# A change to a kernel

A Trainium2 kernel in Tile for eight cores. Each change is traced through the code before it is run; then its result is given, and at the end why.

## The inputs

From the reference program:

~~~python
D_MODEL = 2048
BATCH = 1
SEQ = 256
DEPTH = 1
CHUNK = 64
H_A = 8
DK_A = 128
DV_A = 128
D_A = H_A * DK_A
H_B = 8
DH_B = 128
D_B = H_B * DH_B
N_PAST_CHUNKS = 8
BAND = N_PAST_CHUNKS + 1
REL_FUTURE = CHUNK - 1
REL_PAST = 2 * CHUNK - 1
N_REL = REL_FUTURE + REL_PAST + 1
D_FF = -(-8 * D_MODEL // (3 * 256)) * 256
N_IN = 4 * D_A + 3 * D_B + 2 * D_MODEL
EPS = 1e-6
N_MIXERS = 3
EXPAND = 2
D_INNER = EXPAND * D_MODEL
CHUNK_2 = 128
A_GROUPS = 8
A_GROUP_DIM = D_INNER // A_GROUPS
B_GROUPS = 8
B_GROUP_DIM = D_INNER // B_GROUPS
POOL_WINDOWS = (2, 4, 8, 16)
C_GROUPS = len(POOL_WINDOWS)
C_GROUP_DIM = D_INNER // C_GROUPS
_drawn_inputs = setup_float32
def setup_float32(seed=0):
    out = dict(first_inputs(seed))
    for name, value in second_inputs(seed + 1).items():
        if name != "x":
            out[name + "_2"] = value
    return out
def setup_float32(seed=0):
    import zlib
    import numpy as np
    out = dict(_drawn_inputs(seed))
    spreads = {}
    factors = {'b_gate': 8.0,
     'norm_mix': 5.113,
     'norm_ffn': 15.246,
     'hgrn_lb_logits': 2.679,
     'hgrn_out_gain': 7.382,
     'q_gain': 8.0,
     'k_gain': 8.0,
     'rel_bias': 22.373,
     'a_v_gain_2': 59.624,
     'a_norm_2': 8.0,
     'a_b_s_2': 8.0}
    for name, (base, spread) in spreads.items():
        noise = np.random.default_rng([zlib.crc32(name.encode()), seed]).standard_normal(out[name].shape)
        drawn = base * np.exp(spread * noise) if base else spread * noise
        out[name] = __import__('jax').numpy.asarray(drawn.astype(out[name].dtype))
    for name, factor in factors.items():
        out[name] = (out[name] * factor).astype(out[name].dtype)
    return out
def setup_inputs():
    return {k: jnp.asarray(v).astype(jnp.bfloat16) for k, v in setup_float32(0).items()}
~~~

## The kernel

This version passes the check below. Parts that the changes do not touch are left out, as marked.

~~~python
from contextlib import ExitStack
import numpy as np
import concourse.bass as bass
from concourse import mybir
BF = mybir.dt.bfloat16
F32 = mybir.dt.float32
AF = mybir.ActivationFunctionType
OP = mybir.AluOpType
AX = mybir.AxisListType
ALL = ("core_a", "core_b", "hbm")
EPS = 1e-6
D = 2048
NL = 8
# ... lines 14 to 31 left out
def kernel(tc, ins, outs):
    nc = tc.nc
    groups = [list(range(8))]
    V, S, T, G = nc.vector, nc.scalar, nc.tensor, nc.gpsimd
    pid = nc.sync.partition_id()
    ET = mybir.EngineType
    with ExitStack() as es0:
        def pool(name, bufs=1, kind="sb", **kw):
            f = {"sb": tc.sbuf_pool, "ps": tc.psum_pool}[kind]
            return es0.enter_context(f(name=name, bufs=bufs, **kw))
        cp = pool("const")
# ... lines 43 to 46 left out
        mp = pool("tmp", 2)
# ... lines 48 to 58 left out
        def b4(name, shape=(8, 256)):
            t = b4p.tile([128, 2064], BF, name=name, tag="b4")
            return shaped(t[:, 0:int(np.prod(shape))], shape)
        def acc():
            return accp.tile([128, 512], F32, name="acc", tag="acc")
        def acc2():
            return accp2.tile([128, 512], F32, name="acc2", tag="acc2")
        def tpf():
            return tpp.tile([128, 512], F32, name="tpf", tag="tp")
        def tpb():
            return tpp.tile([128, 1024], BF, name="tpb", tag="tp")
        dst = [dstp.tile([128, 2064], BF, name=f"dst{i}") for i in range(6)]
        vall = [dstp.tile([128, 8, 2], BF, name=f"vall{h}") for h in range(2)]
        def dview(i, shape):
            return shaped(dst[i][:, 0:int(np.prod(shape))], shape)
        cc = es0.enter_context(tc.collective(replica_groups=groups, shared_outs=[d[:] for d in dst + vall], sems=16))
        cursor = [0]
        def exchange(dst_, src, a2a=False):
            sem = cc.sems[cursor[0]]
            cursor[0] += 1
            if a2a:
                n = cc.remote_dma_broadcast_einops(dst_, src, remote_sem=sem, rearrange="R p S f -> S p R f")
            else:
                n = cc.remote_dma_broadcast_einops(dst_, src, remote_sem=sem, repeat="R p f -> S p R f")
            cc.wait_inc(sem, n, acquire=[dst_])
        pending, issued = [], []
        DEPTH = 3
        def gate(ins_):
            pending.append(ins_)
        def dep(d, on):
            tc.add_manual_dep(d.ins, on.ins.name,
                              mybir.DependencyInfo(mybir.DependencyClass.Sync, mybir.DependencyReason.DATA),
                              reason="order")
        def wdma(limit=True, **kw):
            d = nc.sync.dma_start(**kw)
            while pending:
                dep(d, pending.pop())
            return d
        def wtile(shape):
            t = wp.tile([128, 2048], BF, name="w", tag="w")
            return shaped(t[:, 0:int(np.prod(shape))], shape)
# ... lines 100 to 102 left out
        S.dma_start(out=gm16[:], in_=ins["norm_mix"][0, :].rearrange("(j p) -> j p", p=128))
        x_sb = []
        for h in range(2):
            t = b4(f"x{h}", (D,))
            n = 4 if h == 0 else 2
            for i in range(n):
                sl = slice(i * D // n, (i + 1) * D // n)
                wdma(out=t[:, sl], in_=ins["x"][0, h * 128:(h + 1) * 128, sl])
            x_sb.append(t)
# ... lines 112 to 119 stand in the diff
        cst = cp.tile([128, 19 * 128], BF, name="cst")
        ident = cst[:, 0:128]
        anti = cst[:, 128:256]
        suf = cst[:, 256:384]
        lev = cst[:, 384:384 + NL * 128]
        mask = cst[:, 384 + NL * 128:384 + 2 * NL * 128]
        lev3 = lev.rearrange("p (a b) -> p a b", a=NL)
        mask3 = mask.rearrange("p (a b) -> p a b", a=NL)
        identf = cp.tile([128, 128], F32, name="identf")
# ... lines 129 to 139 left out
        def bc_load(ap_, n, name):
            t = cp.tile([128, n], BF, name=name)
            G.dma_start(out=t[:], in_=ap_.partition_broadcast(128))
            return t
        def col_load(ap_, k, name):
            t = cp.tile([128, k], BF, name=name)
            with nc.allow_non_contiguous_dma("small"):
                G.dma_start(out=t[:], in_=ap_.rearrange("(j p) -> p j", p=128))
            f = cp.tile([128, k], F32, name=name + "f")
            return f, t
# ... lines 150 to 161 left out
        G.memset(tb, 0.0)
        for l in range(7):
            hh = 64 >> l
            G.memset(tb[:, l, :].rearrange("p (a b c) -> p a b c", b=2, c=hh)[:, :, 1, :], 1.0)
        nhalf = cp.tile([128, 2], F32, name="nhalf")
        G.memset(nhalf[:], -0.5)
        epst = cp.tile([128, 1], F32, name="epst")
# ... lines 169 to 194 stand in the diff
                wdma(out=bgt[:, 2 * sgm:2 * sgm + 2],
                     in_=ins["b_gate"][0, bass.ds(pid * 256 + sgm * 2048, 256)].rearrange("(j p) -> p j", p=128))
        w_g = ins["w_in"][0, :, 7168:11264].rearrange("(j p) (s c) -> p j s c", p=128, c=2048)
        ds_ = []
        for q in range(4):
            t = wtile((4, 2, 256))
            for sgm in range(2):
                d = wdma(out=t[:, :, sgm, :], in_=w_g[:, q * 4:q * 4 + 4, sgm, bass.ds(pid * 256, 256)])
# ... lines 203 to 208 left out
        wdma(out=xm[:], in_=ins["x"][0, :, bass.ds(pid * 256, 256)].rearrange("(h p) c -> p h c", p=128))
        wP = []
        for nm in ("w_proj_a", "w_proj_b"):
# ... lines 212 to 216 left out
        wO, wf, wFO, wAI, wAO = [], [], [], {}, []
# ... lines 218 to 226 left out
        def load_wf(pc, qs_):
            if len(wf) <= pc:
                wf.append([])
            n = FW[pc]
            for q in qs_:
                t = wtile((4, 2, n))
                for g in range(2):
                    d = wdma(out=t[:, :, g, :], in_=w_f[:, q * 4:q * 4 + 4, g, bass.ds(pid * 704 + pc * 256, n)])
                    if g == 0:
                        limited(d)
                slot(d)
                wf[pc].append(t)
        def load_FO(ks_):
            for k in ks_:
                t = wtile((2048,))
                kn = 128 if k < 5 else 64
# ... lines 243 to 247 left out
        def load_AI(sgm, qs_=range(4)):
            wAI.setdefault(sgm, [])
            for q in qs_:
                t = wtile((4, 512))
                d = wdma(out=t, in_=w_a[:, q * 4:q * 4 + 4, sgm, bass.ds(pid * 512, 512)])
                limited(d)
                slot(d)
                wAI[sgm].append(t)
# ... lines 256 to 265 left out
        def rsqrt_act(out, mean):
            S.activation(out, mean, AF.Ln, bias=epst[:])
            S.activation(out, out, AF.Exp, scale=-0.5)
        def hilo(out, src):
            V.tensor_copy(out[:, 0:1], src)
            V.tensor_tensor(out[:, 1:2], src, out[:, 0:1], op=OP.subtract)
        S.preload_act_table_set("natural_log_exp_and_others")
        hT = ap.tile([128, 16, 256], BF, name="hT")
        gmixf = cp.tile([128, 16], F32, name="gmixf")
# ... lines 275 to 281 stand in the diff
                for jj in range(4):
                    j = j4 * 4 + jj
                    T.transpose(ps[:, jj * 128:(jj + 1) * 128], x_sb[h][:, j * 128:(j + 1) * 128], ident)
                V.tensor_tensor(hT[:, j4 * 4:j4 * 4 + 4, h * 128:(h + 1) * 128],
                                ps[:, 0:512].rearrange("p (a b) -> p a b", a=4),
                                gmixf[:, j4 * 4:j4 * 4 + 4].unsqueeze(2).to_broadcast([128, 4, 128]), op=OP.mult)
            junk = b4("junk", (D,))
            ss = mp.tile([128, 1], F32, name="ssx")
# ... lines 290 to 303 left out
        V.reciprocal(mx[:], mx[:])
        V.tensor_tensor(lb[:], e01[:, 0, :], mx[:], op=OP.mult)
        V.tensor_scalar(lb[:], lb[:], 1e-30, None, op0=OP.max)
        V.tensor_tensor(omlh[:], e01[:, 1, :], mx[:], op=OP.mult)
        V.tensor_scalar(omlh[:], omlh[:], 0.5, None, op0=OP.mult)
        for h in range(2):
            a = cp.tile([128, 1], F32, name=f"hrx{h}")
# ... lines 311 to 316 stand in the diff
        V.tensor_scalar(lev3[:, 7, :], dF[:], 0.0, None, op0=OP.is_ge)
        V.tensor_tensor(tb, tb, lev3[:, 7:8, :].to_broadcast([128, 7, 128]), op=OP.is_equal)
        for l in range(7):
            V.scalar_tensor_tensor(lev3[:, l, :], xF[:], float(64 >> l), tb[:, l, :], op0=OP.is_lt, op1=OP.mult)
        V.scalar_tensor_tensor(dF[:], dF[:], 0.0, xF[:], op0=OP.is_gt, op1=OP.mult)
        for l in range(7):
            V.tensor_scalar(tb[:, l, :], dF[:], float(64 >> l), None, op0=OP.is_ge)
        V.tensor_copy(mask3[:, 0, :], tb[:, 0, :])
        V.tensor_tensor(mask3[:, 1:7, :], tb[:, 1:7, :], tb[:, 0:6, :], op=OP.subtract)
        V.tensor_copy(mask3[:, 7, :], ident)
# ... lines 327 to 333 stand in the diff
        G.tensor_scalar(qkg[:], qkg[:], 128.0 ** -0.5, None, op0=OP.mult)
        G.memset(brev[0:64, 0:64], -1e30)
        dg = mp.tile([128, 2, 128], F32, name="dg", bufs=1)
        for h in range(2):
            G.tensor_scalar(dg[:, h, :], identf[:], rx[h][:], None, op0=OP.mult)
        def proj_q(pss, w, n, q):
            for h in range(2):
                for jj in range(4):
                    j = q * 4 + jj
                    T.matmul(pss[h][:, 0:n], lhsT=hT[:, j, h * 128:(h + 1) * 128], rhs=w[q][:, jj, :, :],
# ... lines 344 to 350 stand in the diff
        lh = mp.tile([128, 2, 2, 128], BF, name="lh", tag="u3")
        kk = mp.tile([128, 2, 128], BF, name="kk", bufs=1)
        qs = mp.tile([128, 2, 128], BF, name="qs", bufs=1)
        gs = mp.tile([128, 2, 128], F32, name="gs", tag="u2")
        vv = mp.tile([128, 2, 128], BF, name="vv", bufs=1)
        for h in range(2):
# ... lines 357 to 382 stand in the diff
            T.transpose(ps[:, h * 256:h * 256 + 128], kk[:, h, :], ident)
            T.transpose(ps[:, h * 256 + 128:h * 256 + 256], qs[:, h, :], ident)
        V.tensor_copy(kqT[:], ps[:, 0:512].rearrange("p (h a b) -> p h a b", h=2, a=2))
        E = [mp.tile([128, NL, 128], BF, name="E", tag="t2a") for _ in range(2)]
# ... lines 387 to 413 stand in the diff
            for l in range(b2 * 4, b2 * 4 + 4):
                o = sps[:, (l - b2 * 4) * 128:(l - b2 * 4 + 1) * 128]
                if l < 7:
                    T.matmul(o, lhsT=kt[h][:, l, :], rhs=qt[h][:, l, :], start=True, stop=True)
                else:
                    T.matmul(o, lhsT=kqT[:, h, 0, :], rhs=kqT[:, h, 1, :], start=True, stop=True)
# ... lines 420 to 451 stand in the diff
        for h in range(2):
            for i in range(2):
# ... lines 454 to 484 stand in the diff
            for h in range(2):
                T.transpose(ps[:, h * 128:(h + 1) * 128], y[:, h, :], ident)
            e = V.tensor_copy(msg[:], ps[:, 0:256].rearrange("p (a b) -> p a b", a=2))
# ... lines 488 to 537 stand in the diff
            for r in range(8):
                T.matmul(psm[:, blk * 256:(blk + 1) * 256], lhsT=wP[0][:, r, blk * 128:(blk + 1) * 128],
                         rhs=yaall[:, r, :, :], start=(r == 0), stop=(r == 7))
        V.scalar_tensor_tensor(mA[:], gT[:, 0:2, :], 1.0, psm[:].rearrange("p (a b) -> p a b", a=2), op0=OP.add, op1=OP.mult)
        mall, xall, x2all = [None] * 2, [None] * 2, [None] * 2
        mmsg = [ap.tile([128, 2, 128], BF, name=f"mmsg{h}") for h in range(2)]
        x1 = [ap.tile([128, 2, 128], F32, name=f"x1T{h}") for h in range(2)]
        xmsg = [ap.tile([128, 258], BF, name=f"xmsg{h}") for h in range(2)]
        ymsg2 = [ap.tile([128, 258], BF, name=f"ymsgb{h}") for h in range(2)]
        x2 = [ap.tile([128, 2, 128], F32, name=f"x2T{h}") for h in range(2)]
        def merge(h):
            hs = slice(h * 128, (h + 1) * 128)
            ps = acc()
            for blk in range(2):
                for r in range(8):
                    T.matmul(ps[:, blk * 128:(blk + 1) * 128], lhsT=wP[1][:, r, blk * 128:(blk + 1) * 128],
                             rhs=yball[:, r, h, :], start=(r == 0), stop=(r == 7))
            m = mp.tile([128, 2, 128], F32, name="mrg", tag="u4")
            V.scalar_tensor_tensor(m[:], gT[:, 2:4, hs], 1.0, ps[:, 0:256].rearrange("p (a b) -> p a b", a=2),
                                   op0=OP.add, op1=OP.mult)
            e = V.tensor_tensor(mmsg[h][:], m[:], mA[:, :, hs], op=OP.add)
# ... lines 559 to 570 stand in the diff
        V.tensor_copy(wsT[:], ps[:, 0:128])
        def send_x(h, xT, gain, msg, dst_, di):
            sq = mp.tile([128, 2, 128], BF, name="sq")
            S.activation(sq[:], xT[:], AF.Square, scale=D ** -0.5)
            V.tensor_tensor(msg[h][:, 0:256].rearrange("p (a b) -> p a b", a=2), xT[:],
                            gain[:].unsqueeze(2).to_broadcast([128, 2, 128]), op=OP.mult)
            sp = tpf()
            for blk in range(2):
                T.matmul(sp[:, 0:1], lhsT=sq[:, blk, :], rhs=onesb[:], start=(blk == 0), stop=(blk == 1))
            V.tensor_copy(msg[h][:, 256:257], sp[:, 0:1])
            e = V.tensor_tensor(msg[h][:, 257:258], sp[:, 0:1], msg[h][:, 256:257], op=OP.subtract)
            dst_[h] = dview(di, (8, 258))
            exchange(dst_[h], msg[h][:])
            return e
        def outp(h):
            ps = tpf()
            for blk in range(2):
                o = ps[:, blk * 128:(blk + 1) * 128]
                T.matmul(o, lhsT=xm[:, h, blk * 128:(blk + 1) * 128], rhs=ident2[:], start=True, stop=False)
                for j in range(16):
# ... lines 591 to 608 stand in the diff
            r = mp.tile([128, 1], F32, name=name)
            rsqrt(r[:], s_[:])
            return r
        part, rcv = [None] * 2, [None] * 2
        actT = [ap.tile([128, 6, 128], BF, name=f"actT{h}") for h in range(2)]
        rff = [None, None]
        def ffn_in(h, pc):
            if pc == 0:
                rff[h] = rstd_all(xall[h], "r1")
            n = FW[pc]
            ps = acc()
            for j in range(16):
                T.matmul(ps[:, 0:2 * n], lhsT=xall[h][:, j // 2, (j % 2) * 128:(j % 2) * 128 + 128],
# ... lines 622 to 628 stand in the diff
            n = FW[pc]
            ps = tpb()
            T.transpose(ps[:, 0:128], act[:, 0:128], ident)
            T.transpose(ps[0:n - 128, 128:256], act[:, 128:n], ident)
            if n == 256:
                V.tensor_copy(actT[h][:, 2 * pc:2 * pc + 2, :], ps[:, 0:256].rearrange("p (a b) -> p a b", a=2))
# ... lines 635 to 660 stand in the diff
                for r in range(8):
                    T.matmul(ps[:, blk * 128:(blk + 1) * 128], lhsT=rcv[h][:, r, blk * 128:(blk + 1) * 128], rhs=ident,
                             start=(r == 0), stop=(r == 7))
            V.tensor_tensor(x2[h][:], ps[:, 0:256].rearrange("p (a b) -> p a b", a=2), x1[h][:], op=OP.add)
# ... lines 665 to 683 stand in the diff
            vss = mp.tile([128, 1], F32, name="vss")
            S.activation(jk[:], v_[:], AF.Square, scale=4096.0 ** -0.5, accum_out=vss[:])
            hilo(vmsg[h][:], vss[:])
            exchange(vall[h][:], vmsg[h][:])
# ... lines 688 to 712 stand in the diff
        def a_t(h, y):
            ps = tpb()
            for i in range(4):
# ... lines 716 to 745 stand in the diff
        a1 = ffn_in(0, 1)
        ffn_t(1, 0, b0)
        b1 = ffn_in(1, 1)
# ... lines 749 to 782 stand in the diff
~~~

## The check

Each version is built for the chip and then run in the instruction-level simulator with its race detector on. The run must end, and the outputs must be finite and agree with the reference within bounds. A version can fail by a data race, a semaphore race, a deadlock, NaN or inf, wrong values, a read of memory that it has not written, or a refusal by the build. The simulator fills memory that was never written with NaN and refuses most reads of bytes that still belong to an earlier tile. Tile gives a tile its slot at its first write; tiles of one tag take their slots in the order in which the code first writes them, while other ready work may be reordered; a deadlock over slots is found when the kernel is built.

## Change 1, to the kernel above

~~~diff
--- before.py
+++ after.py
@@ -112,8 +112,8 @@
         w_in = ins["w_in"][0, :, :].rearrange("(j p) (s c) -> p j s c", p=128, c=1024)
         wA, wB, wG = [], [], []
         for q in range(4):
-            t = wtile((4, 4, 128))
-            for sgm in range(4):
+            t = wtile((4, 3, 128))
+            for sgm in range(3):
                 wdma(out=t[:, :, sgm, :], in_=w_in[:, q * 4:q * 4 + 4, sgm, bass.ds(pid * 128, 128)])
             wA.append(t)
         I32 = mybir.dt.int32
@@ -169,26 +169,24 @@
         G.memset(epst[:], EPS)
         onesf = cp.tile([128, 128], F32, name="onesf")
         G.memset(onesf[:], 1.0)
+        one1 = cp.tile([128, 1], F32, name="one1")
+        G.memset(one1[:], 1.0)
         onesb = cp.tile([128, 1], BF, name="onesb")
         G.memset(onesb[:], 1.0)
         gout = bc_load(ins["hgrn_out_gain"][0, :], 128, "gout")
         qg, qgb = col_load(ins["q_gain"][0, :], 1, "qg")
         kg, kgb = col_load(ins["k_gain"][0, :], 1, "kg")
-        gffn, gffnb = col_load(ins["norm_ffn"][0, :], 2, "gffn")
         brev = cp.tile([128, 256], BF, name="brev")
         e_ap = ext[0:1, 0:256]
         G.dma_start(out=brev[:], in_=bass.AP(tensor=e_ap.tensor, offset=e_ap.offset, ap=[[1, 128], [1, 256]]))
-        gan, ganb = col_load(ins["a_norm_2"][0, :], 2, "gan")
-        bs, bsb = col_load(ins["a_b_s_2"][0, 0, :], 1, "bs")
-        ws = cp.tile([128, 128], BF, name="ws")
-        G.dma_start(out=ws[:], in_=ins["a_w_s_2"][0, 0, :, :])
-        vgain = bc_load(ins["a_v_gain_2"][0, :], 512, "vgain")
-        fnorm = bc_load(ins["final_norm_2"][:], 256, "fnorm")
         for q in range(4):
             t = wtile((4, 3, 128))
             for sgm in range(3):
                 wdma(out=t[:, :, sgm, :], in_=w_in[:, q * 4:q * 4 + 4, 4 + sgm, bass.ds(pid * 128, 128)])
             wB.append(t)
+        wS = wtile((16, 128))
+        for q in range(2):
+            wdma(out=wS[:, q * 8:q * 8 + 8, :], in_=w_in[:, q * 8:q * 8 + 8, 3, bass.ds(pid * 128, 128)])
         bgt = cp.tile([128, 4], BF, name="bgt")
         with nc.allow_non_contiguous_dma("small"):
             for sgm in range(2):
@@ -275,7 +273,7 @@
         ps = tpb()
         T.transpose(ps[:, 0:16], gm16[:], ident[0:16, 0:16])
         V.tensor_copy(gmixf[:], ps[:, 0:16])
-        rx, hrx, rxs = [], [], []
+        rx, hrx, rxs, nrx = [], [], [], []
         for h in range(2):
             for j4 in range(4):
                 ps = tpb()
@@ -311,6 +309,7 @@
             b = cp.tile([128, 1], F32, name=f"rxs{h}")
             V.tensor_scalar(a[:], rx[h][:], 0.5, None, op0=OP.mult)
             V.tensor_scalar(b[:], rx[h][:], 128.0 ** -0.5, None, op0=OP.mult)
+            nrx.append(cp.tile([128, 1], F32, name=f"nrx{h}"))
             hrx.append(a)
             rxs.append(b)
         V.tensor_scalar(suf, dF[:], 0.0, None, op0=OP.is_lt)
@@ -327,7 +326,7 @@
         V.tensor_scalar(anti, sF[:], 0.0, None, op0=OP.is_equal)
         V.tensor_scalar(identf[:], xF[:], 0.0, None, op0=OP.is_equal)
         V.tensor_scalar(ident2[:], xF[:], 0.0, 2.0, op0=OP.is_equal, op1=OP.mult)
-        for f, t in ((qg, qgb), (kg, kgb), (gffn, gffnb), (gan, ganb), (bs, bsb)):
+        for f, t in ((qg, qgb), (kg, kgb)):
             G.tensor_copy(f[:], t[:])
         qkg = cp.tile([128, 1], F32, name="qkg")
         G.tensor_tensor(qkg[:], qg[:], kg[:], op=OP.mult)
@@ -344,7 +343,7 @@
                              start=(j == 0), stop=(j == 15))
         psA = [acc(), acc()]
         for q in range(4):
-            proj_q(psA, wA, 512, q)
+            proj_q(psA, wA, 384, q)
         th = mp.tile([128, 2, 128], F32, name="th0", tag="u1")
         f = mp.tile([128, 2, 128], F32, name="f", tag="u1")
         lf = mp.tile([128, 2, 128], F32, name="lf", tag="u2")
@@ -357,26 +356,17 @@
             S.activation(th[:, h, :], psA[h][:, 128:256], AF.Tanh, scale=hrx[h][:])
         for h in range(2):
             S.activation(qs[:, h, :], psA[h][:, 0:128], AF.Silu, scale=rx[h][:])
-        for h in range(2):
-            S.activation(gs[:, h, :], psA[h][:, 384:512], AF.Silu, scale=rx[h][:])
         S.preload_act_table_set("natural_log_exp_and_others")
         V.scalar_tensor_tensor(f[:], th[:], 1.0, omlh[:].unsqueeze(1).to_broadcast([128, 2, 128]), op0=OP.add, op1=OP.mult)
         V.tensor_tensor(f[:], f[:], lb[:].unsqueeze(1).to_broadcast([128, 2, 128]), op=OP.add)
+        S.activation(lf[:], f[:], AF.Ln)
         V.tensor_scalar(kk[:], f[:], -1.0, 1.0, op0=OP.mult, op1=OP.add)
-        S.activation(lf[:], f[:], AF.Ln)
         for h in range(2):
             V.tensor_scalar(vv[:, h, :], psA[h][:, 256:384], rx[h][:], None, op0=OP.mult)
-        G.tensor_tensor(gs[:], gs[:], gout[:].unsqueeze(1).to_broadcast([128, 2, 128]), op=OP.mult)
         V.tensor_copy(lh[:, 0, :, :], lf[:])
         V.tensor_tensor(lh[:, 1, :, :], lf[:], lh[:, 0, :, :], op=OP.subtract)
         psB = [acc2(), acc2()]
         proj_q(psB, wB, 384, 0)
-        ps = tpf()
-        rbc = cp.tile([128, 256], F32, name="rbc")
-        for h in range(2):
-            T.matmul(ps[:, h * 128:(h + 1) * 128], lhsT=onesf[:], rhs=dg[:, h, :], start=True, stop=True)
-        V.tensor_copy(rbc[:], ps[:, 0:256])
-        proj_q(psB, wB, 384, 1)
         kqT = mp.tile([128, 2, 2, 128], BF, name="kqT", tag="u3")
         ps = tpb()
         for h in range(2):
@@ -387,27 +377,18 @@
         qt = [mp.tile([128, NL, 128], BF, name="qt", tag="t2b") for _ in range(2)]
         kt = [mp.tile([128, NL, 128], BF, name="kt", tag="t2c") for _ in range(2)]
         sc = [mp.tile([128, NL * 128], BF, name="sc", tag="t2d") for _ in range(2)]
-        for h in range(2):
-            for b2 in range(2):
-                sl = slice(b2 * 512, (b2 + 1) * 512)
-                dps = acc()
-                T.matmul(dps[:], lhsT=lh[:, 0, h, :], rhs=lev[:, sl], start=True, stop=False)
-                T.matmul(dps[:], lhsT=lh[:, 1, h, :], rhs=lev[:, sl], start=False, stop=True)
-                S.activation(E[h][:, b2 * 4:b2 * 4 + 4, :], dps[:].rearrange("p (a b) -> p a b", a=4), AF.Exp)
-                lo, hi = b2 * 4, b2 * 4 + 4
-                kh = min(hi, 7)
-                V.tensor_tensor(kt[h][:, lo:kh, :], E[h][:, lo:kh, :],
-                                kqT[:, h, 0:1, :].to_broadcast([128, kh - lo, 128]), op=OP.mult)
-                V.tensor_tensor(qt[h][:, lo:hi, :], E[h][:, lo:hi, :],
-                                kqT[:, h, 1:2, :].to_broadcast([128, hi - lo, 128]), op=OP.mult)
-        sp = tpf()
-        T.matmul(sp[:, 0:128], lhsT=suf, rhs=lh[:, 0, 0, :], start=True, stop=False)
-        T.matmul(sp[:, 0:128], lhsT=suf, rhs=lh[:, 1, 0, :], start=False, stop=True)
-        esf = mp.tile([128, 128], BF, name="es", bufs=1)
-        S.activation(esf[:], sp[:, 0:128], AF.Exp)
-        ks = mp.tile([128, 128], BF, name="ks", bufs=1)
-        G.tensor_tensor(ks[:], kk[:, 0, :], esf[:], op=OP.mult)
-        proj_q(psB, wB, 384, 2)
+        def decay(h, b2):
+            sl = slice(b2 * 512, (b2 + 1) * 512)
+            dps = acc()
+            T.matmul(dps[:], lhsT=lh[:, 0, h, :], rhs=lev[:, sl], start=True, stop=False)
+            T.matmul(dps[:], lhsT=lh[:, 1, h, :], rhs=lev[:, sl], start=False, stop=True)
+            S.activation(E[h][:, b2 * 4:b2 * 4 + 4, :], dps[:].rearrange("p (a b) -> p a b", a=4), AF.Exp)
+            lo, hi = b2 * 4, b2 * 4 + 4
+            kh = min(hi, 7)
+            V.tensor_tensor(kt[h][:, lo:kh, :], E[h][:, lo:kh, :],
+                            kqT[:, h, 0:1, :].to_broadcast([128, kh - lo, 128]), op=OP.mult)
+            V.tensor_tensor(qt[h][:, lo:hi, :], E[h][:, lo:hi, :],
+                            kqT[:, h, 1:2, :].to_broadcast([128, hi - lo, 128]), op=OP.mult)
         def scores(h, b2):
             sl = slice(b2 * 512, (b2 + 1) * 512)
             sps = acc()
@@ -420,32 +401,39 @@
             V.tensor_tensor(sc[h][:, sl], sps[:], mask[:, sl], op=OP.mult)
         st = cp.tile([128, 128], BF, name="state")
         ya = mp.tile([128, 2, 128], BF, name="ya", bufs=1)
-        ops = [None, None]
+        ops = []
         def hgrn_o(h):
-            ops[h] = tpf()
-            o = ops[h][:, 0:128]
+            if h == 0:
+                ob = acc()
+                ops.extend([ob[:, 0:128], ob[:, 128:256]])
+            o = ops[h]
             if h == 1:
                 T.matmul(o, lhsT=qt[1][:, 7, :], rhs=st[:], start=True, stop=False)
             for l in range(8):
                 T.matmul(o, lhsT=sc[h][:, l * 128:(l + 1) * 128], rhs=vv[:, h, :], start=(h == 0 and l == 0), stop=(l == 7))
-        def hgrn_fin(h):
-            o = ops[h][:, 0:128]
-            ss = mp.tile([128, 1], F32, name="sso")
+        sso = mp.tile([128, 2], F32, name="sso", bufs=1)
+        def hgrn_sq(h):
             jk = mp.tile([128, 128], BF, name="jk")
-            S.activation(jk[:], o, AF.Square, scale=128.0 ** -0.5, accum_out=ss[:])
-            rsqrt_act(ss[:], ss[:])
-            V.scalar_tensor_tensor(ya[:, h, :], o, ss[:], gs[:, h, :], op0=OP.mult, op1=OP.mult)
+            S.activation(jk[:], ops[h], AF.Square, scale=128.0 ** -0.5, accum_out=sso[:, h:h + 1])
+        decay(0, 0)
+        decay(0, 1)
+        proj_q(psB, wB, 384, 1)
+        decay(1, 0)
+        decay(1, 1)
+        sp = tpf()
+        T.matmul(sp[:, 0:128], lhsT=suf, rhs=lh[:, 0, 0, :], start=True, stop=False)
+        T.matmul(sp[:, 0:128], lhsT=suf, rhs=lh[:, 1, 0, :], start=False, stop=True)
+        esf = mp.tile([128, 128], BF, name="es", bufs=1)
+        S.activation(esf[:], sp[:, 0:128], AF.Exp)
+        ks = mp.tile([128, 128], BF, name="ks", bufs=1)
+        G.tensor_tensor(ks[:], kk[:, 0, :], esf[:], op=OP.mult)
+        proj_q(psB, wB, 384, 2)
         scores(0, 0)
         scores(0, 1)
+        proj_q(psB, wB, 384, 3)
         sp2 = tpf()
         T.matmul(sp2[:, 0:128], lhsT=ks[:], rhs=vv[:, 0, :], start=True, stop=True)
         V.tensor_copy(st[:], sp2[:, 0:128])
-        scores(1, 0)
-        scores(1, 1)
-        hgrn_o(0)
-        hgrn_fin(0)
-        proj_q(psB, wB, 384, 3)
-        hgrn_o(1)
         ssq = mp.tile([128, 2, 2], F32, name="ssqk", bufs=1)
         qk = [mp.tile([128, 2, 128], F32, name="qk", tag="u4") for _ in range(2)]
         vb = [cp.tile([128, 128], BF, name=f"vb{h}") for h in range(2)]
@@ -454,31 +442,84 @@
                 jk = mp.tile([128, 128], BF, name="jk")
                 S.activation(jk[:], psB[h][:, i * 128:(i + 1) * 128], AF.Square, scale=rxs[h][:], accum_out=ssq[:, h, i:i + 1])
         rsqrt_act(ssq[:], ssq[:])
-        hgrn_fin(1)
+        scores(1, 0)
+        scores(1, 1)
         for h in range(2):
             for i in range(2):
                 V.tensor_scalar(qk[h][:, i, :], psB[h][:, i * 128:(i + 1) * 128], rx[h][:], ssq[:, h, i:i + 1],
                                 op0=OP.mult, op1=OP.mult)
+        hgrn_o(0)
+        hgrn_o(1)
         for h in range(2):
             S.activation(vb[h][:], psB[h][:, 256:384], AF.Copy, scale=rx[h][:])
+        hgrn_sq(0)
+        hgrn_sq(1)
+        rsqrt_act(sso[:], sso[:])
+        psG = acc()
+        for h in range(2):
+            for j in range(16):
+                T.matmul(psG[:, h * 128:(h + 1) * 128], lhsT=hT[:, j, h * 128:(h + 1) * 128], rhs=wS[:, j, :],
+                         start=(j == 0), stop=(j == 15))
+        kTs = cp.tile([128, 256], F32, name="kTs")
+        qT = [mp.tile([128, 128], F32, name="qT") for _ in range(2)]
+        sg = mp.tile([128, 2, 128], F32, name="sg", tag="u1")
+        for h in range(2):
+            G.tensor_scalar(nrx[h][:], rx[h][:], -1.0, None, op0=OP.mult)
+            S.activation(sg[:, h, :], psG[:, h * 128:(h + 1) * 128], AF.Exp, scale=nrx[h][:])
         bg2 = cp.tile([128, 4], F32, name="bg2")
         G.tensor_scalar(bg2[:], bgt[:], 0.5, None, op0=OP.mult)
-        gps = [acc(), acc(), acc2(), acc2()]
+        gffn, gffnb = col_load(ins["norm_ffn"][0, :], 2, "gffn")
+        gan, ganb = col_load(ins["a_norm_2"][0, :], 2, "gan")
+        bs, bsb = col_load(ins["a_b_s_2"][0, 0, :], 1, "bs")
+        ws = cp.tile([128, 128], BF, name="ws")
+        G.dma_start(out=ws[:], in_=ins["a_w_s_2"][0, 0, :, :])
+        vgain = bc_load(ins["a_v_gain_2"][0, :], 512, "vgain")
+        fnorm = bc_load(ins["final_norm_2"][:], 256, "fnorm")
+        for f_, t_ in ((gffn, gffnb), (gan, ganb), (bs, bsb)):
+            G.tensor_copy(f_[:], t_[:])
+        gps = [acc(), acc(), None, None]
         def gates(q, jr=range(4), ii=range(4)):
             for jj in jr:
                 j = q * 4 + jj
                 for i in ii:
                     T.matmul(gps[i][:, 0:256], lhsT=wG[q][:, jj, i // 2, (i % 2) * 128:(i % 2) * 128 + 128],
                              rhs=hT[:, j, :], start=(j == 0), stop=(j == 15))
-        gates(0, ii=range(2))
-        kTs = cp.tile([128, 256], F32, name="kTs")
-        qT = [mp.tile([128, 128], F32, name="qT") for _ in range(2)]
         for h in range(2):
             ps = tpf()
             for i in range(2):
                 T.transpose(ps[:, i * 128:(i + 1) * 128], qk[h][:, i, :], identf[:])
             V.tensor_scalar(qT[h][:], ps[:, 0:128], qkg[:], None, op0=OP.mult)
-            S.activation(kTs[:, h * 128:(h + 1) * 128], ps[:, 128:256], AF.Copy)
+            V.tensor_copy(kTs[:, h * 128:(h + 1) * 128], ps[:, 128:256])
+        S.activation(sg[:], sg[:], AF.Ln, bias=one1[:])
+        S.activation(sg[:], sg[:], AF.Exp, scale=-1.0)
+        gps[2:] = [acc2(), acc2()]
+        gates(0)
+        P = [mp.tile([128, 256], BF, name="P") for _ in range(2)]
+        sm = [mp.tile([128, 1], F32, name="sm") for _ in range(2)]
+        for h in range(2):
+            nk = (h + 1) * 128
+            sp = tpf()
+            T.matmul(sp[:, 0:nk], lhsT=qT[h][:], rhs=kTs[:, 0:nk], start=True, stop=False, skip_group_check=True)
+            if h == 1:
+                T.matmul(sp[:, 0:128], lhsT=brev[:, 128:256], rhs=anti, start=False, stop=False, skip_group_check=True)
+            T.matmul(sp[:, h * 128:h * 128 + 128], lhsT=brev[:, 0:128], rhs=anti, start=False, stop=True, skip_group_check=True)
+            nm = mp.tile([128, 1], F32, name="nm")
+            V.tensor_reduce(nm[:], sp[:, 0:nk], axis=AX.X, op=OP.max, negate=True)
+            S.activation(P[h][:, 0:nk], sp[:, 0:nk], AF.Exp, bias=nm[:], accum_out=sm[h][:])
+        for h in range(2):
+            V.scalar_tensor_tensor(gs[:, h, :], psG[:, h * 128:(h + 1) * 128], rx[h][:], sg[:, h, :], op0=OP.mult, op1=OP.mult)
+        V.tensor_tensor(gs[:], gs[:], gout[:].unsqueeze(1).to_broadcast([128, 2, 128]), op=OP.mult)
+        for h in range(2):
+            V.reciprocal(sm[h][:], sm[h][:])
+        gates(1)
+        PT = mp.tile([128, 3, 128], BF, name="PT", bufs=1)
+        ps = tpb()
+        T.transpose(ps[:, 0:128], P[0][:, 0:128], ident)
+        T.transpose(ps[:, 128:256], P[1][:, 0:128], ident)
+        T.transpose(ps[:, 256:384], P[1][:, 128:256], ident)
+        V.tensor_copy(PT[:], ps[:, 0:384].rearrange("p (a b) -> p a b", a=3))
+        for h in range(2):
+            V.scalar_tensor_tensor(ya[:, h, :], ops[h], sso[:, h:h + 1], gs[:, h, :], op0=OP.mult, op1=OP.mult)
         def y_send(y, name, di):
             msg = ap.tile([128, 2, 128], BF, name=name)
             ps = tpb()
@@ -488,50 +529,30 @@
             d = dview(di, (8, 2, 128))
             exchange(d.rearrange("p r a b -> p r (a b)"), msg[:].rearrange("p a b -> p (a b)"))
             return d, e
-        gates(1, ii=range(2))
-        yaall, _ = y_send(ya, "yamsg", 0)
-        P = [mp.tile([128, 256], BF, name="P") for _ in range(2)]
-        sm = [mp.tile([128, 1], F32, name="sm") for _ in range(2)]
-        for h in range(2):
-            nk = (h + 1) * 128
-            sp = tpf()
-            T.matmul(sp[:, 0:nk], lhsT=qT[h][:], rhs=kTs[:, 0:nk], start=True, stop=False, skip_group_check=True)
-            if h == 1:
-                T.matmul(sp[:, 0:128], lhsT=brev[:, 128:256], rhs=anti, start=False, stop=False, skip_group_check=True)
-            T.matmul(sp[:, h * 128:h * 128 + 128], lhsT=brev[:, 0:128], rhs=anti, start=False, stop=True, skip_group_check=True)
-            nm = mp.tile([128, 1], F32, name="nm")
-            V.tensor_reduce(nm[:], sp[:, 0:nk], axis=AX.X, op=OP.max, negate=True)
-            S.activation(P[h][:, 0:nk], sp[:, 0:nk], AF.Exp, bias=nm[:], accum_out=sm[h][:])
-            V.reciprocal(sm[h][:], sm[h][:])
-        gates(2, ii=range(2))
-        PT = mp.tile([128, 3, 128], BF, name="PT", bufs=1)
-        ps = tpb()
-        T.transpose(ps[:, 0:128], P[0][:, 0:128], ident)
-        T.transpose(ps[:, 128:256], P[1][:, 0:128], ident)
-        T.transpose(ps[:, 256:384], P[1][:, 128:256], ident)
-        V.tensor_copy(PT[:], ps[:, 0:384].rearrange("p (a b) -> p a b", a=3))
-        gates(3, ii=range(2))
+        gates(2, jr=range(2))
         yb = mp.tile([128, 2, 128], BF, name="yb", bufs=1)
         op_ = tpf()
         T.matmul(op_[:, 0:128], lhsT=PT[:, 0, :], rhs=vb[0][:], start=True, stop=True)
         T.matmul(op_[:, 128:256], lhsT=PT[:, 1, :], rhs=vb[0][:], start=True, stop=False)
         T.matmul(op_[:, 128:256], lhsT=PT[:, 2, :], rhs=vb[1][:], start=False, stop=True)
+        yaall, _ = y_send(ya, "yamsg", 0)
         for h in range(2):
             V.tensor_scalar(yb[:, h, :], op_[:, h * 128:(h + 1) * 128], sm[h][:], None, op0=OP.mult)
-        gates(0, ii=range(2, 4))
+        gates(2, jr=range(2, 4))
         yball, e = y_send(yb, "ybmsg", 1)
         gate(e)
         load_wO(range(2))
+        ps = tpf()
+        rbc = cp.tile([128, 256], F32, name="rbc")
+        for h in range(2):
+            T.matmul(ps[:, h * 128:(h + 1) * 128], lhsT=onesf[:], rhs=dg[:, h, :], start=True, stop=True)
+        V.tensor_copy(rbc[:], ps[:, 0:256])
+        gates(3)
         gT = ap.tile([128, 4, 256], F32, name="gT")
-        def gate_fin(ii):
-            for i in ii:
-                V.tensor_tensor(gT[:, i, :], gps[i][:, 0:256], rbc[:], op=OP.mult)
-                S.activation(gT[:, i, :], gT[:, i, :], AF.Tanh, bias=bg2[:, i:i + 1], scale=0.5)
         S.preload_act_table_set("silu_and_others")
-        gate_fin(range(2))
-        for q in range(1, 4):
-            gates(q, ii=range(2, 4))
-        gate_fin(range(2, 4))
+        for i in range(4):
+            V.tensor_tensor(gT[:, i, :], gps[i][:, 0:256], rbc[:], op=OP.mult)
+            S.activation(gT[:, i, :], gT[:, i, :], AF.Tanh, bias=bg2[:, i:i + 1], scale=0.5)
         mA = mp.tile([128, 2, 256], F32, name="mA", tag="t2a")
         psm = acc()
         for blk in range(2):
@@ -559,12 +580,14 @@
             mall[h] = dview(2 + h, (8, 2, 128))
             exchange(mall[h].rearrange("p r a b -> p r (a b)"), mmsg[h][:].rearrange("p a b -> p (a b)"))
             return e
-        e = merge(0)
-        gate(e)
-        load_wf(0, (0,))
+        def warm(n):
+            ps = acc()
+            for _ in range(n):
+                T.matmul(ps[:], lhsT=ident, rhs=lev[:, 0:512], start=True, stop=True)
+        merge(0)
         e = merge(1)
         gate(e)
-        load_wf(0, (1,))
+        load_wf(0, (0, 1))
         wsT = cp.tile([128, 128], F32, name="wsT")
         ps = tpb()
         T.transpose(ps[:, 0:128], ws[:], ident)
@@ -591,18 +614,19 @@
                     T.matmul(o, lhsT=wO[j // 8][:, j % 8, blk * 128:(blk + 1) * 128],
                              rhs=mall[h][:, j // 2, j % 2, :], start=False, stop=(j == 15))
             V.tensor_scalar(x1[h][:], ps[:, 0:256].rearrange("p (a b) -> p a b", a=2), 0.5, None, op0=OP.mult)
+        warm(6)
         outp(0)
         outp(1)
-        e = send_x(0, x1[0], gffn, xmsg, xall, 4)
+        send_x(0, x1[0], gffn, xmsg, xall, 4)
+        e = send_x(1, x1[1], gffn, xmsg, xall, 5)
+        warm(8)
         gate(e)
-        load_wf(0, (2,))
-        e = send_x(1, x1[1], gffn, xmsg, xall, 5)
-        gate(e)
-        load_wf(0, (3,))
+        load_wf(0, (2, 3))
         load_wf(1, range(4))
         load_wf(2, range(4))
         load_FO(range(6))
         load_AI(1)
+        load_AI(0, range(2))
         def rstd_all(src, name):
             s_ = mp.tile([128, 1], F32, name=name + "s")
             V.tensor_reduce(s_[:], src[:, :, 256:258], axis=AX.XY, op=OP.add)
@@ -622,7 +646,7 @@
                          rhs=wf[pc][j // 4][:, j % 4, :, :], start=(j == 0), stop=(j == 15))
             sl = mp.tile([128, 256], F32, name="sil", tag="u1")
             S.activation(sl[:, 0:n], ps[:, 0:n], AF.Silu, scale=rff[h][:])
-            act = mp.tile([128, 256], BF, name="actf")
+            act = mp.tile([128, 256], BF, name="actf", bufs=3)
             V.scalar_tensor_tensor(act[:, 0:n], ps[:, n:2 * n], rff[h][:], sl[:, 0:n], op0=OP.mult, op1=OP.mult)
             return act
         def ffn_t(h, pc, act):
@@ -635,26 +659,34 @@
             else:
                 V.tensor_copy(actT[h][:, 4, :], ps[:, 0:128])
                 V.tensor_copy(actT[h][0:64, 5, :], ps[0:64, 128:256])
-        def outproj(h, nk, lhs, w, dst, rc, di):
-            dst[h] = b4(f"part{h}")
-            rc[h] = dview(di + h, (8, 256))
-            for g in range(4):
-                ps = acc()
-                for k in range(nk):
-                    l, kn = lhs(k)
-                    T.matmul(ps[:], lhsT=l, rhs=w[k][0:kn, g * 512:(g + 1) * 512], start=(k == 0), stop=(k == nk - 1))
-                o = dst[h][:, 2 * g:2 * g + 2, :].rearrange("p a b -> p (a b)")
-                if g % 2 == 0:
-                    e = V.tensor_copy(o, ps[:])
-                else:
-                    S.activation(o, ps[:], AF.Copy)
-            exchange(rc[h], dst[h], a2a=True)
+        def evac(dst_, g, ps):
+            o = dst_[:, 2 * g:2 * g + 2, :].rearrange("p a b -> p (a b)")
+            if g % 2 == 0:
+                S.activation(o, ps[:], AF.Copy)
+                return None
+            return V.tensor_copy(o, ps[:])
+        def ffn_out(h, act2, mid=None):
+            part[h] = b4(f"part{h}")
+            rcv[h] = dview(h, (8, 256))
+            pss = [acc() for _ in range(4)]
+            def mm(g, ks_):
+                for k in ks_:
+                    kn = 128 if k < 5 else 64
+                    T.matmul(pss[g][:], lhsT=actT[h][0:kn, k, :], rhs=wFO[k][0:kn, g * 512:(g + 1) * 512],
+                             start=(k == 0), stop=(k == 5))
+            mm(0, range(4))
+            mm(1, range(4))
+            ffn_t(h, 2, act2)
+            if mid:
+                mid()
+            mm(2, range(4))
+            for g in (0, 1, 2):
+                mm(g, range(4, 6))
+                evac(part[h], g, pss[g])
+            mm(3, range(6))
+            e = evac(part[h], 3, pss[3])
+            exchange(rcv[h], part[h], a2a=True)
             return e
-        def ffn_out(h):
-            def lhs(k):
-                kn = 128 if k < 5 else 64
-                return actT[h][0:kn, k, :], kn
-            return outproj(h, 6, lhs, wFO, part, rcv, 0)
         def x2_sum(h):
             ps = tpf()
             for blk in range(2):
@@ -665,19 +697,18 @@
         part2, rcv2 = [None] * 2, [None] * 2
         vmsg = [ap.tile([128, 2], BF, name=f"vmsg{h}") for h in range(2)]
         ygT = [ap.tile([128, 4, 128], BF, name=f"ygT{h}") for h in range(2)]
-        ra, hra, vps, us = [None] * 2, [None] * 2, [None] * 2, [None] * 2
-        def aproj(h, sgm):
-            ps = acc()
-            for j in range(16):
-                T.matmul(ps[:], lhsT=x2all[h][:, j // 2, (j % 2) * 128:(j % 2) * 128 + 128],
-                         rhs=wAI[sgm][j // 4][:, j % 4, :], start=(j == 0), stop=(j == 15))
-            return ps
-        def a_v(h):
+        ra, hra, vps, us, vst = [None] * 2, [None] * 2, [None] * 2, [None] * 2, [None] * 2
+        def a_rstd(h):
             ra[h] = rstd_all(x2all[h], "r2")
-            hr = mp.tile([128, 1], F32, name="hr2")
-            V.tensor_scalar(hr[:], ra[h][:], 0.5, None, op0=OP.mult)
-            hra[h] = hr
-            pv = aproj(h, 1)
+            hra[h] = mp.tile([128, 1], F32, name="hr2")
+            V.tensor_scalar(hra[h][:], ra[h][:], 0.5, None, op0=OP.mult)
+        def aproj(ps, h, sgm, qs_):
+            for q in qs_:
+                for jj in range(4):
+                    j = q * 4 + jj
+                    T.matmul(ps[:], lhsT=x2all[h][:, j // 2, (j % 2) * 128:(j % 2) * 128 + 128],
+                             rhs=wAI[sgm][q][:, jj, :], start=(j == 0), stop=(j == 15))
+        def v_fin(h, pv):
             v_ = mp.tile([128, 512], F32, name="gv", tag="t2a")
             S.activation(v_[:], pv[:], AF.Gelu_apprx_tanh, scale=ra[h][:])
             jk = mp.tile([128, 512], BF, name="jkv", bufs=1)
@@ -688,25 +719,27 @@
             vp = mp.tile([128, 512], BF, name="vp", tag="u2")
             V.tensor_tensor(vp[:], v_[:], vgain[:], op=OP.mult)
             vps[h] = vp
-        def a_u(h):
-            pu = aproj(h, 0)
+        def u_fin(h, pu):
             u = mp.tile([128, 512], F32, name="u", tag="t2b")
             S.activation(u[:], pu[:], AF.Gelu_apprx_tanh, scale=ra[h][:])
             us[h] = u
-        def a_g(h):
-            pg = aproj(h, 2)
-            th = mp.tile([128, 512], F32, name="th", tag="t2c")
-            S.activation(th[:], pg[:], AF.Tanh, scale=hra[h][:])
-            V.scalar_tensor_tensor(th[:], th[:], 1.0, pg[:], op0=OP.add, op1=OP.mult)
-            V.scalar_tensor_tensor(us[h][:], th[:], hra[h][:], us[h][:], op0=OP.mult, op1=OP.mult)
-        def a_mix(h):
+        def g_fin(h, pg):
+            t_ = mp.tile([128, 512], F32, name="th", tag="t2c")
+            S.activation(t_[:], pg[:], AF.Tanh, scale=hra[h][:])
+            V.scalar_tensor_tensor(t_[:], t_[:], 1.0, pg[:], op0=OP.add, op1=OP.mult)
+            V.scalar_tensor_tensor(us[h][:], t_[:], hra[h][:], us[h][:], op0=OP.mult, op1=OP.mult)
+        def v_rstd(h):
             vs = mp.tile([128, 1], F32, name="vs")
             V.tensor_reduce(vs[:], vall[h][:], axis=AX.XY, op=OP.add)
             rsqrt(vs[:], vs[:])
             wss = mp.tile([128, 128], BF, name="wss")
             V.tensor_scalar(wss[:], wsT[:], vs[:], None, op0=OP.mult)
-            psv = acc()
-            T.matmul(psv[:], lhsT=wss[:], rhs=vps[h][:], start=True, stop=True)
+            vst[h] = wss
+        def mix(h):
+            psv = acc2()
+            T.matmul(psv[:], lhsT=vst[h][:], rhs=vps[h][:], start=True, stop=True)
+            return psv
+        def y_fin(h, psv):
             y = mp.tile([128, 512], BF, name="yg", tag="u3")
             V.scalar_tensor_tensor(y[:], psv[:], bs[:], us[h][:], op0=OP.add, op1=OP.mult)
             return y
@@ -716,30 +749,44 @@
                 T.transpose(ps[:, i * 128:(i + 1) * 128], y[:, i * 128:(i + 1) * 128], ident)
             V.tensor_copy(ygT[h][:], ps[:, 0:512].rearrange("p (a b) -> p a b", a=4))
         def a_out(h):
-            def lhs2(k):
-                return ygT[h][:, k, :], 128
-            return outproj(h, 4, lhs2, wAO, part2, rcv2, 2)
+            part2[h] = b4(f"part2{h}")
+            rcv2[h] = dview(2 + h, (8, 256))
+            for g in range(4):
+                ps = acc()
+                for k in range(4):
+                    T.matmul(ps[:], lhsT=ygT[h][:, k, :], rhs=wAO[k][:, g * 512:(g + 1) * 512], start=(k == 0), stop=(k == 3))
+                evac(part2[h], g, ps)
+            exchange(rcv2[h], part2[h], a2a=True)
         fmsg = [ap.tile([128, 258], BF, name=f"fmsg{h}") for h in range(2)]
-        fall = [None, None]
+        fall, fps = [None, None], [None, None]
+        def fin_pre(h):
+            fps[h] = acc2()
+            for blk in range(2):
+                T.matmul(fps[h][:, blk * 128:(blk + 1) * 128], lhsT=x2[h][:, blk, :], rhs=identf[:], start=(blk == 0), stop=False,
+                         skip_group_check=True)
         def fin_sum(h):
-            ps = tpf()
-            for blk in range(2):
-                o = ps[:, blk * 128:(blk + 1) * 128]
-                T.matmul(o, lhsT=x2[h][:, blk, :], rhs=identf[:], start=True, stop=False)
-                for r in range(8):
-                    T.matmul(o, lhsT=ident, rhs=rcv2[h][:, r, blk * 128:(blk + 1) * 128], start=False, stop=(r == 7))
-            V.tensor_tensor(fmsg[h][:, 0:256], ps[:, 0:256], fnorm[:], op=OP.mult)
+            ps = fps[h]
+            for r in range(8):
+                T.matmul(ps[:, 0:256], lhsT=ident, rhs=rcv2[h][:, r, :], start=False, stop=(r == 7), skip_group_check=True)
             jk = mp.tile([128, 256], BF, name="jkf")
             fss = mp.tile([128, 1], F32, name="fss")
             S.activation(jk[:], ps[:, 0:256], AF.Square, scale=D ** -0.5, accum_out=fss[:])
+            V.tensor_tensor(fmsg[h][:, 0:256], ps[:, 0:256], fnorm[:], op=OP.mult)
             hilo(fmsg[h][:, 256:258], fss[:])
             fall[h] = dview(h, (8, 258))
             exchange(fall[h], fmsg[h][:])
         def fin_out(h):
             r = rstd_all(fall[h], "rf")
             o = b4(f"o{h}")
-            V.tensor_scalar(o, fall[h][:, :, 0:256], r[:], None, op0=OP.mult)
-            nc.sync.dma_start(out=outs[0][0, h * 128:(h + 1) * 128, :], in_=o.rearrange("p a b -> p (a b)"))
+            for c in range(2):
+                oc = o[:, c * 4:c * 4 + 4, :]
+                if c == 0:
+                    V.tensor_scalar(oc, fall[h][:, 0:4, 0:256], r[:], None, op0=OP.mult)
+                else:
+                    S.activation(oc, fall[h][:, 4:8, 0:256], AF.Copy, scale=r[:])
+                q = nc.sync if c == 0 else nc.scalar
+                q.dma_start(out=outs[0][0, h * 128:(h + 1) * 128, c * 1024:(c + 1) * 1024],
+                            in_=oc.rearrange("p a b -> p (a b)"))
         a0 = ffn_in(0, 0)
         b0 = ffn_in(1, 0)
         ffn_t(0, 0, a0)
@@ -749,34 +796,54 @@
         ffn_t(0, 1, a1)
         a2 = ffn_in(0, 2)
         ffn_t(1, 1, b1)
-        ffn_t(0, 2, a2)
-        e = ffn_out(0)
+        e = ffn_out(0, a2)
         gate(e)
-        load_AI(0)
+        load_AI(0, range(2, 4))
         b2 = ffn_in(1, 2)
-        ffn_t(1, 2, b2)
-        x2_sum(0)
+        def mid():
+            x2_sum(0)
+        e2 = ffn_out(1, b2, mid)
         e = send_x(0, x2[0], gan, ymsg2, x2all, 4)
         gate(e)
         load_AI(2)
-        e = ffn_out(1)
-        gate(e)
+        gate(e2)
         load_AO()
-        a_v(0)
+        a_rstd(0)
+        pv = acc2()
+        aproj(pv, 0, 1, range(4))
         x2_sum(1)
+        pu = acc2()
+        aproj(pu, 0, 0, range(2))
         send_x(1, x2[1], gan, ymsg2, x2all, 5)
-        a_u(0)
-        a_g(0)
-        a_v(1)
-        y0 = a_mix(0)
-        a_u(1)
+        v_fin(0, pv)
+        aproj(pu, 0, 0, range(2, 4))
+        u_fin(0, pu)
+        v_rstd(0)
+        a_rstd(1)
+        pg = acc()
+        aproj(pg, 0, 2, range(4))
+        g_fin(0, pg)
+        psv = mix(0)
+        y0 = y_fin(0, psv)
+        pv = acc()
+        aproj(pv, 1, 1, range(4))
+        v_fin(1, pv)
         a_t(0, y0)
-        a_g(1)
+        pu = acc()
+        aproj(pu, 1, 0, range(4))
+        u_fin(1, pu)
+        v_rstd(1)
+        pg = acc2()
+        aproj(pg, 1, 2, range(4))
+        psv = mix(1)
+        g_fin(1, pg)
+        y1 = y_fin(1, psv)
         a_out(0)
-        y1 = a_mix(1)
-        fin_sum(0)
+        fin_pre(0)
+        fin_pre(1)
         a_t(1, y1)
         a_out(1)
+        fin_sum(0)
         fin_out(0)
         fin_sum(1)
         fin_out(1)
~~~

### Trace

1. Diff in order.
- wA shrinks from 4 to 3 segments. `wS`, a new tag "w" tile, takes segment 3.
- `one1` and `nrx` are added. The gffn, gan, bs, ws, vgain and fnorm loads move later.
- proj_q(psA) goes to width 384. The gate silu and rbc move.
- `decay` becomes a function. The HGRN outputs share one acc bank `ob`; `sso` is [128,2].
- `psG` is a new acc bank and `sg` uses tag u1. kTs moves to V, and gates are regrouped.
- `warm` adds dummy matmuls. The wf and AI loads are regrouped; actf gets bufs=3.
- ffn_out holds four acc tiles. aproj and its finishers are split over acc and acc2.
- fin_pre/fin_sum share an open group in acc2. fin_out is split over V/S and two DMA queues.

2. wA and wS. `t = wtile((4, 3, 128))` is 1536 elements of 2048. `rhs=w[q][:, jj, :, :]` gives 3×128=384, matching `proj_q(psA, wA, 384, q)`. Readers use 0:128, 128:256 and 256:384, and nothing reads 384:512 any more. wS is 16×128=2048. q=0 fills j 0..7 and q=1 fills j 8..15, segment 3, the former gate segment. psG reads wS[:, j, :] for j=0..15, all written.

3. Moved loads: is any read early? brev is still loaded before the scores. qg and kg are copied in the shortened loop before qkg. gffn first serves send_x(0, x1...), ws the transpose to wsT, bs y_fin, vgain v_fin and fnorm fin_sum. All are traced after the new `col_load`/`bc_load` and `G.tensor_copy(f_[:], t_[:])`. No read precedes its writer.

4. Gate arithmetic. nrx=-rx, written by G before the Exp. sg = exp(-z), then `AF.Ln, bias=one1[:]` gives ln(1+e^-z), then Exp with scale -1 gives sigmoid(z). gs = psG*rx*sg = silu(z), then times gout. Could exp overflow? It needs z near -88. With norm_mix scaled by 5.113 the spread of z should be several units, though the base draws are not printed; an overflow looks remote. Exp and Ln share the preloaded set. psG is the only PSUM input of the V instruction.

5. The `ob` bank. hgrn_o(0): l=0 start, l=7 stop, columns 0:128. hgrn_o(1): the st matmul has start=True at 128:256, clearing the bank's bits, then l=0..7 accumulate. Does the clear harm group 0? By the Trainium skill's PSUM page it clears bits, not data, and group 0 has stopped in trace order. Both go on the same queue, and matmuls complete in program order. An interleaving would need PE reordering inside one tile; the surviving blk loops rely on the same order, and what the builder guarantees here is not printed. The risk is kept but small.
hgrn_sq reads both halves after the writes; ya reads later, with ob still live.

6. Slots in the middle section. Live acc tiles at gates(0): ob, psG, gps[0], gps[1], that is four. The pool lines are left out. With four acc, two acc2 and two tp the eight banks fit. If acc had fewer, gps[1] or gps[0] would wait for psG or ob. psG is released by the gs instruction, which needs sg, rx and psG only; ob by ya, which needs sso and gs. Neither needs gates(0), so there is no cycle. gps[2:] take acc2 after the readers of psB (ssq, qk, vb), all traced earlier and not depending on gates. tp: op_ is released by yb, and y_send(ya) takes one more; two suffice.

7. Gates coverage: gates(0), gates(1), gates(2) with jj 0,1 then 2,3, and gates(3): j=0..15 for each i, start at 0, stop at 15. rbc is made before the gT products. dg and onesf are written early.

8. Tags. u1: th0, f, then sg, later sil, all first written in code order; th0 and f are dead by sg. u2: lf, gs, later vp twice. u3: lh, kqT, then yg. E to mA on t2a is as before. actf with bufs=3 holds a0,b0,a1. Added space is about 0.5 KiB.

9. warm(n): `T.matmul(ps[:], lhsT=ident, rhs=lev[:, 0:512]...)`, width 512 fp32, one bank. ident and lev are written. The result is never read, and its own acc tile is released after the last matmul.

10. ffn_out, h=0. mm(0,0..3) and mm(1,0..3) read actT blocks 0..3, written by ffn_t pc 0 and 1, both called before. ffn_t(h,2) then writes blocks 4 and 5[0:64]; k=5 uses kn=64. For g=0,1,2: k 4..5, evac; then g=3 over 0..5, evac. Starts at k=0, stops at k=5, one bank each. Do the four tiles deadlock? pss[3] is first written after evac of 0. With three or four slots it flows; with two, pss[2] waits for mm(0,4..5), which does not depend on it and may be issued. `evac(part[h], 3, pss[3])` is odd, so it returns a V instruction, and gate(e) gets no None.
h=1: mid runs x2_sum(0), which reads rcv[0], set by ffn_out(0). Every core sent part0 earlier in the same program, so no cross-core cycle.

11. Loads on SP. AI(1) four, AI(0) q 0,1, then gated AI(0) q 2,3, AI(2), AO. wAI[0] is appended 0,1,2,3, and `wAI[sgm][q]` fits. Each gate instruction needs only weights queued earlier: ffn_out(0) needs wf and FO, send_x(0,x2) needs rcv[0], e2 needs wf and FO. wf[0] is filled by (0,1) then (2,3). `limited` and `slot` are left out. No backward wait shows.

12. Cross-core reuse of dst. dst[4] x2all[0]: the sender needs rcv[0] from all, each sent after that core's ffn_in(0,·). dst[5] likewise through rcv[1]. dst[0] as fall[0]: the sender needs rcv2[0] from all, which follows each core's x2_sum(0) through x2all[0]. dst[1] follows through x2all[1]. dst[2], dst[3] follow outp. Exchanges: 2+2+2+2+2+2+2+2=16, equal to sems=16.

13. acc2 in the tail. pv, pu; v_fin(0) frees pv, u_fin(0) frees pu; psv(0); pg(1) and psv(1) both live; then fps[0], fps[1]. At most two at once. `mix(1)` before g_fin(1) needs only vst[1], vps[1]. y_fin(1) follows g_fin(1), so us[1] is complete.

14. fin_pre. blk 0 start=True clears the bank and writes 0:128; blk 1 start=False finds clear bits and overwrites 128:256. fin_sum adds [0:256] over r=0..7 with all bits set. No other tile has this bank while fps[h] lives, so there is no second clear. This follows the skill's rule that clear bits mean overwrite.

15. fin_out. c=0: V on slots 0..3, columns 0..1023, sync queue; c=1: S Copy with pointer scale, columns 1024..2047, scalar queue. The ranges are disjoint and complete. DVE and ACT may read and write SBUF here.

16. Weighing. No certain fault was found. The riskiest new access is the open group in fps[h], closed by `start=(blk == 0)` together with the bank held until fin_sum. What remains is hidden pool depths and the order of the two groups in `ob`. The forecast is a pass.

Verdict before the run: it passes the check (chance of passing: 84 in 100).

### Result

The version passed the check.

## Why change 1 passed

A near version deadlocked:

~~~text
concourse.bass_interp.DeadlockException: Deadlock detected!
Tile tpb_1569 (needed by I-1570, InstMatmult from kernel.py::749) is waiting for a slot of tag 'tp' of pool 'tp' (bufs=2); all of that tag's slots are held by tpf_1563, tpf_1566.
If the tiles on a line above must be live at the same time, raise bufs= for their tag or give some of them another tag.
Core 0, ins I-1571, InstMatmult from kernel.py::749 deadlocked waiting for instruction I-1570, InstMatmult from kernel.py::749 to start in instruction I-1571
Core 0, ins I-1572, InstMatmult from kernel.py::749 deadlocked waiting for instruction I-1570, InstMatmult from kernel.py::749 to start in instruction I-1572
[cut]
~~~

From that version to this one:

~~~diff
--- before.py
+++ after.py
@@ -761,7 +761,7 @@
         fall, fps = [None, None], [None, None]
         def fin_pre(h):
-            fps[h] = tpf()
+            fps[h] = acc2()
             for blk in range(2):
-                T.matmul(fps[h][:, blk * 128:(blk + 1) * 128], lhsT=x2[h][:, blk, :], rhs=identf[:], start=True, stop=False,
+                T.matmul(fps[h][:, blk * 128:(blk + 1) * 128], lhsT=x2[h][:, blk, :], rhs=identf[:], start=(blk == 0), stop=False,
                          skip_group_check=True)
         def fin_sum(h):
~~~

The place most likely to break is `fin_pre`. Both calls stand before `a_t(1, y1)`, yet each `fps[h]` stays live until `fin_sum(h)`, traced after `a_out(1)`.

The line that keeps it right is `fps[h] = acc2()`. By then pg and the second psv, the two earlier acc2 tiles, have readers in `g_fin(1)` and `y_fin(1)`, traced before `fin_pre(0)`. Tag "tp" stays free for the transposes.

The near version used `tpf()`. Its message says tag 'tp' has bufs=2, both held by tpf_1563 and tpf_1566, while tpb_1569 waits at kernel.py::749. The last hunk header but one of change 1 puts line 749 at the transpose in `a_t`, so tpb_1569 is the `ps = tpb()` of `a_t(1, y1)`, and the two tiles numbered just before it are the `fps` tiles. Slots go out in first-write order, and the message shows that the later `fin_sum` did not release one in time. That rule comes from the check text and the message.

The second differing line matters too. With `start=True` on both blocks, blk 1 clears the bits of the whole bank, so the first `start=False` matmul of `fin_sum` (r=0) overwrites columns 0:128, the later ones add to it, and that half of x2 is lost (the Trainium skill's PSUM page). This is not run, since the build stopped first. `start=(blk == 0)` clears once, and blk 1 overwrites where its bits are clear.

On a chip. No chip run of this version is shown, and a pass in the simulator leaves that open.

The trace in hindsight. Steps 13 and 14 decided it: at most two acc2 tiles live in the tail, and one bank clear per `fps[h]`. Recounted, both hold, as do 16 exchanges, the gates' j=0..15 and step 10's start and stop flags.

Step 10's aside, "with two, pss[2] waits for mm(0,4..5), which does not depend on it and may be issued", was a guess: there `evac` of pss[0] is traced after the first write of pss[2], the shape that deadlocked in the near version.

Step 6 rested on left-out pool depths; the message prints only bufs=2 for 'tp'. Its "so there is no cycle" for an acc pool with fewer slots is the same guess as in step 10: the readers that would free psG and ob, `gs` and `ya`, are traced after `gates(0)`, and the near version shows that a release which needs no data from the waiting tile can still come too late. Step 4's input range and step 5's group order in `ob` were also partly guessed. The pass settles slots at the build, and values and group order for the simulator only.

To carry over. When a PSUM tile is opened early and finished late, count the live tiles of its tag against every tile of that tag first written in between. When two column groups stay open in one bank and quadrant, check that no matmul there but the first carries the start flag.
